# Layer stack: pooling mixer, attention, gated convolution, and feed-forward blocks

A Trainium2 kernel in raw Bass, and a series of changes to it. Each change is traced through the code, then its result is given.

The kernel keeps the activations in SBUF and streams weights through four `raw` slots with DMAs issued by SP. ACT and DVE split operands into a high and a low part, and in `three` the PE forms a product from three matmuls into PSUM. In the convolution stage the 31 taps of each of eight channel blocks are shared out: the PE takes the first ones as diagonal matmuls on shifted copies of `hc`, GpSimd adds up products, and the DVE does "own" taps with their running sum in `taps` and "late" taps on top of the PE's bank. DVE iteration `c` evicts the second half of channel `c`, writes `hc`, runs own taps of `c` and late taps of `c - 1` with the eviction of the first half of `c + 1` among them, and then collects `c - 1`. Counting semaphores such as `acc_free`, `hc_ready`, `conv_done` and `hv_ready` order the engines.

## The inputs

The reference program's inputs, by name, type and shape:

~~~text
x: float32 [1, 512, 1024]
pool_w: float32 [1, 4, 256, 256]
pool_b: float32 [1, 4, 256]
pool_scale: float32 [1, 1024]
attn_w_qkv: float32 [1, 1024, 1536]
attn_b_qkv: float32 [1, 1536]
attn_sinks: float32 [1, 16]
attn_w_o: float32 [1, 1024, 1024]
norm_mix: float32 [2, 1024]
norm_ffn: float32 [2, 1024]
ffn_w_in: float32 [2, 1024, 5632]
ffn_conv_w: float32 [2, 3, 5632]
ffn_conv_b: float32 [2, 5632]
ffn_w_out: float32 [2, 2816, 1024]
norm_f: float32 [1024]
mix_norm_2: float32 [1, 1024]
mlp_norm_2: float32 [1, 1024]
mlp_w1_2: float32 [1, 1024, 4096]
mlp_w2_2: float32 [1, 4096, 1024]
a_w_in_2: float32 [1, 1024, 2048]
a_b_in_2: float32 [1, 2048]
a_conv_w_2: float32 [1, 31, 1024]
a_conv_b_2: float32 [1, 1024]
a_ln_g_2: float32 [1, 1024]
a_ln_b_2: float32 [1, 1024]
a_w_out_2: float32 [1, 1024, 1024]
a_b_out_2: float32 [1, 1024]
b_w_in_2: float32 [0, 1024, 3072]
b_conv_w_2: float32 [0, 3, 1024]
b_w_out_2: float32 [0, 1024, 1024]
c_w_qkv_2: float32 [0, 1024, 3072]
c_q_norm_2: float32 [0, 64]
c_k_norm_2: float32 [0, 64]
c_w_f_2: float32 [0, 1024, 16]
c_b_f_2: float32 [0, 16]
c_w_out_2: float32 [0, 1024, 1024]
d_w_in_2: float32 [0, 1024, 3072]
d_w_g1_2: float32 [0, 1024, 16]
d_w_g2_2: float32 [0, 16, 512]
d_b_g_2: float32 [0, 512]
d_o_norm_2: float32 [0, 256]
d_w_out_2: float32 [0, 1024, 1024]
~~~

## The kernel

This version passes the check below. Parts that the changes do not touch are left out, as marked.

~~~python
from contextlib import ExitStack
import numpy as np
import concourse.bass as bass
from concourse import mybir
F32 = mybir.dt.float32
F32R = mybir.dt.float32r
ALU = mybir.AluOpType
ACT = mybir.ActivationFunctionType
AX_X = mybir.AxisListType.X
P = 128
D = 1024
T = 512
C = D // P
NBLK = T // P
EPS = 1e-6
WINDOWS = (2, 4, 8, 16)
PAD = max(WINDOWS)
HEADS, KV, HD = 16, 4, 64
REP = HEADS // KV
FF_PAIRS = 2816 // P
FF_PARTS = (8, 8, 6)
MLP_PARTS = (8, 8, 8, 8)
TAPS = 31
PE_TAPS = (8, 6, 6, 8, 8, 8, 14, 18)
SHIFTS = 2
GROUP = P // SHIFTS
GATE_AT = 8
DIAGS = 3
POOL_TAPS = (11, 11, 11, 11, 11, 10, 9, 5)
LATE_TAPS = (0, 6, 10, 12, 12, 13, 8, 0)
LATE_START = (2, 2, 2, 0, 0, 0, 0, 6)
PARTS = 6
SLOTS = 4
AHEAD = 3
KT = 8
MASKED = -1.0e30
OVERLAY = 17584
MIX_STEPS = 16
VEC_PARTS = [("pool_b", C), ("pool_scale", C), ("g_mix0", C), ("g_mix1", C), ("g_ffn0", C), ("g_ffn1", C),
             ("g_final", C), ("g_mix2", C), ("g_mlp2", C), ("b_qkv", 12), ("b_in", 2 * C), ("conv_b", C),
             ("ln_g", C), ("ln_b", C), ("b_out", C), ("sinks", HEADS), ("glu", 2 * FF_PAIRS * 8),
             ("conv_w", C * TAPS)]
VEC = {}
_at = 0
for _name, _n in VEC_PARTS:
    VEC[_name] = _at
    _at += _n
VEC_COLS = _at
CST_DIST, CST_INV, CST_ID = 0, 2 * P, 2 * P + PAD
CST_COLS = CST_ID + P
SLOPE = [float(np.float32(2.0 ** (-8.0 / HEADS * (h + 1)))) for h in range(HEADS)]
QKV_ORDER = (8, 10, 0, 1, 2, 3, 9, 11, 4, 5, 6, 7)
FIRST_UNITS = 6
STEPS = [(pr, n, ih) for pr in range(2) for n in range(NBLK) for ih in range(2)]
QKV_SLOT_TILES, WO_SLOT_TILES = 7, 8
WO_SLOT = 7
WO_HALVES = [(kh, th, c) for kh in range(2) for th in range(2) for c in range(C)]
SPLIT_SLOT = {0: (9,), 1: (10,), 2: (11,), 4: (12,), 5: (13,), 6: (14,), 7: (15,), 12: (16,), 13: (17,), 14: (18,), 15: (19,)}
QKV_EVICT_SLOT = {1: 6, 3: 8}
QKV_EVICT_EARLY = {3: 7, 5: 9, 6: 10, 7: 11}
QKV_OUT_SLOT = {2: 6, 3: 7, 4: 8, 5: 9, 6: 10, 7: 11}
V1_SLOT = 4
HALF_SLOT = 16
class Phase:
    def __init__(self, name, weights, units, tiles, unit, chain):
        self.name, self.weights, self.units, self.tiles = name, weights, units, tiles
        self.unit, self.chain = unit, chain
        self.end_chain = chain + (2 * units if name == "pool" else units)
def plan(w):
    phases, unit, chain = {}, 0, 0
    def add(name, weights, units, tiles):
        nonlocal unit, chain
        phases[name] = ph = Phase(name, weights, units, tiles, unit, chain)
        unit, chain = unit + units, ph.end_chain
# ... lines 75 to 93 left out
def row(t, c):
    if isinstance(c, int):
        return t[:, c, :]
    return t[:, bass.ds(c, 1), :].rearrange("p o n -> p (o n)")
def col(t, e):
    return t[:, e:e + 1] if isinstance(e, int) else t[:, bass.ds(e, 1)]
# ... lines 100 to 110 left out
def build(nc, xT, vec_in, cst_in, w_in, out):
    ph, UNITS, CHAINS = plan(w_in)
    order = list(ph.values())
    with ExitStack() as ctx:
        def sb(name, shape, dt=F32, scope=ctx):
            return scope.enter_context(nc.sbuf_tensor(name, shape, dt))
        def sem(name):
            return ctx.enter_context(nc.semaphore(name))
# ... lines 119 to 173 left out
        bank = [ctx.enter_context(nc.psum_tensor(f"bank{b}", [P, T], F32)) for b in range(8)]
# ... lines 175 to 209 left out
        act_lo = sem("act_lo")
        qkv_ready = sem("qkv_ready")
        vT_done = sem("vT_done")
        v_ready = sem("v_ready")
        scores_done = sem("scores_done")
        wo_done = sem("wo_done")
        wo_free = sem("wo_free")
        q_scales = sem("q_scales")
        biased = sem("biased")
        max_steps = sem("max_steps")
        exp_done = sem("exp_done")
        den_steps = sem("den_steps")
        pT_done = sem("pT_done")
        pT_ready = sem("pT_ready")
        pv_done = sem("pv_done")
        p_scaled = sem("p_scaled")
        o_hi = sem("o_hi")
        o_lo = sem("o_lo")
        x2_ready = sem("x2_ready")
        sig_ready = sem("sig_ready")
        hc_ready = sem("hc_ready")
        hc_shifted = [sem(f"hc_shifted{b}") for b in range(2)]
        pairs_loaded = sem("pairs_loaded")
        diag_ready = sem("diag_ready")
        conv_done = sem("conv_done")
        tapped_ready = sem("tapped_ready")
        tapped_steps = sem("tapped_steps")
        tap_steps = sem("tap_steps")
        late_steps = sem("late_steps")
        own_added = sem("own_added")
        hv_ready = sem("hv_ready")
        mean_done = sem("mean_done")
        xc_ready = sem("xc_ready")
        xcsq_ready = sem("xcsq_ready")
        early_pair = sem("early_pair")
        late_sums = sem("late_sums")
        sqsum_done = sem("sqsum_done")
        ln_scaled = sem("ln_scaled")
        ln_silu = sem("ln_silu")
        ln_hi = sem("ln_hi")
        ln_lo = sem("ln_lo")
        stored = sem("stored")
        ident = cst[:, CST_ID:CST_ID + P]
        def v(name, e=0):
            return col(vec, VEC[name] + e)
        qb, qs = pbs, q_scale
        dist = cst[:, CST_DIST:CST_DIST + 2 * P]
        def o_at(t, s):
            pr, n, ih = STEPS[s]
            return t[:, 4 * pr:4 * pr + 4, n * P:(n + 1) * P].rearrange("p (h i) q -> p h i q", h=2)[:, :, ih, :]
        def wo_unit_end(j):
            return WO_HALVES[j][1] == 1 and WO_HALVES[j][2] % 2 == 1
        def wo_ends(j):
            return sum(wo_unit_end(i) for i in range(j + 1))
        def wait_wo_evicted(eng, j):
            if wo_unit_end(j):
                eng.wait_ge(acc_free, ph["wo"].chain + wo_ends(j))
            else:
                eng.wait_ge(wo_free, j + 1 - wo_ends(j))
        def square_of(c):
            return sq[:, c] if c < 2 else tmp[:, c - 2] if c < 6 else gate[:, c - 6]
        on = slice(PAD, PAD + P + PAD)
        NORMS = ["pool", "ffn0", "qkv", "ffn1", "ain", "mlp"]
        GAIN = {"pool": "g_mix0", "ffn0": "g_ffn0", "qkv": "g_mix1", "ffn1": "g_ffn1", "mlp": "g_mlp2"}
        X = {"ffn0": 0, "qkv": C, "ffn1": 2 * C, "ain": 4 * C, "mlp": 5 * C}
        SS = {"ffn0": 1, "qkv": 10, "ffn1": 19, "ain": 36, "mlp": 36 + 17}
        SQ = {"ffn0": 0, "qkv": 8, "ffn1": 16, "ain": 32, "mlp": 48}
        ND = {"ffn0": 0, "qkv": 1, "ffn1": 2, "ain": 3, "mlp": 5}
        RR = {"pool": 0, "ffn0": 1, "qkv": 2, "ffn1": 3, "ain": 4, "mlp": 7}
# ... lines 279 to 288 left out
        def used(unit):
            return 2 * unit + 2 if isinstance(unit, int) and unit < 4 else unit + 5
        def loads(base, i, k):
            return 16 * (i + (base + k) // SLOTS + 1)
        block = ctx.enter_context(nc.Block())
        @block.sync
        def _(sp):
# ... lines 296 to 312 left out
            def load_qkv(p, e):
                sp.wait_ge(lo_done, p.unit + e - SLOTS + 1)
                sp.dma_start(raw[:, e % SLOTS, :], p.weights[QKV_ORDER[e]]).then_inc(w_loaded[e % SLOTS], 16)
            def load_wo(p, e):
                kh, c = e // SLOTS, 2 * (e % SLOTS)
                sp.wait_ge(lo_done, p.unit + e - SLOTS + 1)
                sp.dma_start(raw[:, e % SLOTS, :].rearrange("p (c n) -> p c n", c=2),
                             p.weights[c:c + 2, :, 4 * kh * P:4 * (kh + 1) * P].rearrange("c p n -> p c n"))\
                    .then_inc(w_loaded[e % SLOTS], 16)
            def load_pairs():
                w, i = VEC["conv_w"], CST_ID
                for s in range(SHIFTS):
                    rows = slice(s * GROUP, (s + 1) * GROUP)
                    sp.dma_start(pair_id[rows, :], cst_in[0:GROUP, i:i + GROUP]).then_inc(pairs_loaded, 16)
                    for g in range(SHIFTS):
                        n = C * TAPS - s
                        sp.dma_start(pair_w[rows, g, 0:n], vec_in[g * GROUP:(g + 1) * GROUP, w + s:w + s + n])\
                            .then_inc(pairs_loaded, 16)
            def shift_hc(c):
                n = PE_TAPS[c] - SHIFTS + T
                sp.wait_ge(hc_ready, c + 2)
                if c >= 2:
                    sp.wait_ge(conv_done, c - 1)
                for g in range(SHIFTS):
                    for s in range(SHIFTS):
                        sp.dma_start(shifted[s * GROUP:(s + 1) * GROUP, c % 2, g, 0:n],
                                     hc[g * GROUP:(g + 1) * GROUP, c % 2, s:s + n]).then_inc(hc_shifted[c % 2], 16)
            def load_conv_stage():
                ain, aout = ph["ain"], ph["aout"]
                shifts = {min(2 * c + KT - 1, 2 * C + SLOTS): c for c in range(C)}
                for n in range(ain.units + aout.units):
                    p, e = (ain, n) if n < ain.units else (aout, n - ain.units)
                    load(p, e // SLOTS, e % SLOTS)
                    if n in shifts:
                        shift_hc(shifts[n])
            for p in order:
                if p.name in ("qkv", "wo"):
                    if p.name == "qkv":
                        load_pairs()
                    for e in range(p.units):
                        (load_qkv if p.name == "qkv" else load_wo)(p, e)
                elif p.name == "ain":
                    load_conv_stage()
                elif p.name != "aout":
                    run(sp, lambda i: [load(p, i, k) for k in range(SLOTS)], p.units // SLOTS)
            last = ph["mlp_down3"]
            for c in range(C):
                sp.wait_ge(acc_free, last.chain + c + 1)
                sp.dma_start(out[:, c, :], res[:, c, :]).then_inc(stored, 16)
            sp.wait_ge(stored, 16 * C)
        @block.gpsimd
        def _(pool):
# ... lines 365 to 382 left out
            for s in range(len(STEPS)):
# ... lines 384 to 386 left out
                nc.gpsimd.tensor_tensor(a, a, stat[:, 5, s, :].rearrange("p (i o) -> p i o", o=1)
                                        .broadcast_to([P, REP, 2 * P - k0]), ALU.mult).then_inc(p_scaled, 1)
            for m in range(2 * C):
                at = slice(m // C * 2 * P, (m // C + 1) * 2 * P)
# ... lines 391 to 396 left out
            for c in range(C):
                if c >= 2:
                    pool.wait_ge(hv_ready, c - 1)
                for k in range(1, POOL_TAPS[c]):
                    a = tapped[:, made % PARTS, :] if k == 1 else prod[:, c % 2, :]
# ... lines 402 to 408 left out
            pool.wait_ge(xcsq_ready, 4)
            nc.gpsimd.tensor_tensor(square_of(2), square_of(2), square_of(3), ALU.add).then_inc(early_pair, 1)
            add_squares("mlp")
        @block.tensor
        def _(pe):
            def three(out_, hi, lo, mh, ml, first, last):
                nc.tensor.matmul(out_, hi, mh, start=first, stop=False)
                nc.tensor.matmul(out_, hi, ml, start=False, stop=False)
                return nc.tensor.matmul(out_, lo, mh, start=False, stop=last)
            def chain(p, i, k, hi, lo):
                chain_no = p.chain + SLOTS * i + k
                pe.wait_ge(lo_done, p.unit + SLOTS * i + k + 1)
                pe.wait_ge(acc_free, chain_no - 3)
                for t in range(p.tiles):
                    w = slice(t * P, (t + 1) * P)
# ... lines 424 to 426 left out
            def first_chains(name, norm_name, n=2):
                p = ph[name]
                pe.wait_ge(lo_done, p.unit + n)
                pe.wait_ge(acc_free, p.chain + n - 4)
                for t in range(C):
                    if t == C - 2:
# ... lines 433 to 442 left out
            def sum_features(name, which=0):
                adds = 17 if name in ("ain", "ffn1") else 9
                pe.wait_ge(ssum_ready, SS[name] + adds)
                if which == 0:
                    pe.wait_ge(rms_ready, RR[name])
                nc.tensor.matmul(norm[which][:], ones[:], ssum[:, which, :], start=True, stop=True)\
                    .then_inc(norm_done, 1)
# ... lines 450 to 459 left out
            def down(name, buf, acts_before):
                p = ph[name]
                pe.wait_ge(act_lo, acts_before + p.tiles)
                run(pe, lambda i: [chain(p, i, k, ahi[:, buf], alo[:, buf]) for k in range(SLOTS)],
                    C // SLOTS)
            def feed_forward(kind, parts):
                for q in range(len(parts)):
                    project(f"{kind}_up{q}", kind if q == 0 else None)
                    if q:
                        down(f"{kind}_down{q - 1}", (q - 1) % 2, act0[f"{kind}_up{q - 1}"])
                q = len(parts) - 1
                down(f"{kind}_down{q}", q % 2, act0[f"{kind}_up{q}"])
            def project_pooled(g):
                pe.wait_ge(x_in[g], 16)
                pe.wait_ge(lo_done, g + 1)
                for h in range(2):
                    n = 2 * g + h
                    if n >= 4:
                        pe.wait_ge(acc_free, n - 3)
                    for e in range(2):
                        b = 2 * h + e
# ... lines 481 to 492 left out
            def window_mean(c):
                g, o = divmod(c, 2)
                if o == 0:
                    pe.wait_ge(acc_free, 2 * g + 2)
                if c >= 4:
                    pe.wait_ge(pooled, c - 3)
# ... lines 499 to 522 left out
            def keys(n):
                return P if n == 0 else 0
# ... lines 525 to 571 left out
            def qkv_tile(x):
                u, t = FIRST_UNITS + x // C, x % C
                k, w = u % SLOTS, slice(t * P, (t + 1) * P)
                if t == 0:
                    pe.wait_ge(lo_done, p.unit + u + 1)
                    pe.wait_ge(acc_free, p.chain + u - 1)
                mm = three(acc[u % 2][:], whi[:, k, w], wlo[:, k, w], xh[:, t, :], xl[:, t, :], t == 0, t == C - 1)
                if t == C - 1:
                    mm.then_inc(chain_done, 1)
            def wo_tile(x):
# ... lines 582 to 588 left out
                if t == 0:
                    pe.wait_ge(lo_done, unit + 1)
                    pe.wait_ge(o_lo, 8 * kh + 4 * th + 4)
                    if j < 2:
                        pe.wait_ge(acc_free, wo.chain - 1 + j)
                    elif last_pass and c in (2, 3):
                        pe.wait_ge(biased, REP * len(STEPS))
                    else:
                        wait_wo_evicted(pe, j - 4 if last_pass and c >= 4 else j - 2)
                mm = three(at[:, 0:2 * P], whi[:, k, w], wlo[:, k, w], ohi[:, 4 * kh + t, tok_],
                           olo[:, 4 * kh + t, tok_], t == 0, t == 3)
# ... lines 600 to 602 left out
            def dense(s):
                if s < WO_SLOT:
                    for _, x in zip(range(QKV_SLOT_TILES), qkv_left):
                        qkv_tile(x)
                else:
                    for _ in range(WO_SLOT_TILES):
                        wo_tile(next(wo_left))
# ... lines 610 to 616 left out
            chain(p, 1, 1, xh, xl)
            for s in range(last + 4):
                if s == 0:
                    dense(s)
                if s <= last:
                    scores(s)
                if 0 <= s - 2 <= last:
                    transposes(s - 2)
                if s == V1_SLOT:
                    value_transposes(1)
                if s >= 3:
                    values(s - 3)
                if s:
                    dense(s)
            for x in wo_left:
                wo_tile(x)
            wait_wo_evicted(pe, len(WO_HALVES) - 3)
            feed_forward("ffn1", FF_PARTS)
            p = ph["ain"]
            def convolve(c):
                b = c % 2
                pe.wait_ge(hc_shifted[b], 16 * SHIFTS * SHIFTS * (c // 2 + 1))
                pe.wait_ge(diag_ready, c + 1)
                if c >= 2:
                    pe.wait_ge(hv_ready, c - 1)
                pairs = PE_TAPS[c] // SHIFTS
                for q in range(pairs):
                    for g in range(SHIFTS):
                        mm = nc.tensor.matmul(bank[6 + b][g * GROUP:(g + 1) * GROUP, :], dg[:, c % DIAGS, q, g, :],
                                              shifted[:, b, g, SHIFTS * q:SHIFTS * q + T],
                                              start=(q == 0), stop=(q == pairs - 1))
                mm.then_inc(conv_done, 1)
            def feature_sum(c):
                if c == 0:
                    pe.wait_ge(rms_ready, RR["ain"] + 2)
                pe.wait_ge(hv_ready, c + 1)
                mm = nc.tensor.matmul(norm[0][:], ones[:], hv[:, c, :], start=(c == 0), stop=(c == C - 1))
                if c == C - 1:
                    mm.then_inc(mean_done, 1)
            for c in range(C):
                if c == 0:
                    first_chains("ain", "ain")
                for k in (2 * (c % 2), 2 * (c % 2) + 1) if c else ():
# ... lines 660 to 672 left out
            pe.wait_ge(lo_done, p.unit + 2)
            pe.wait_ge(acc_free, p.chain - 2)
            for t in range(C):
                pe.wait_ge(ln_lo, t + 1)
# ... lines 677 to 686 left out
        def _(act):
# ... lines 688 to 712 left out
            def root(name, which=0):
                act.wait_ge(norm_done, ND[name] + 1)
                nc.scalar.activation(rms[:], norm[which][:], ACT.Sqrt, scale=1.0 / D, bias=eps[:, 0:1])\
                    .then_inc(rms_ready, 1)
            def finish(name, norm_name, reads_done):
                p = ph[name]
                def step(i):
                    for k in range(SLOTS):
                        split_hi(p.unit, i, k + AHEAD)
                        act.wait_ge(acc_free, p.chain + SLOTS * i + k + 1)
                        prepare(norm_name, SLOTS * i + k, k % 2, reads_done)
                run(act, step, C // SLOTS)
            def plain(name, peel_last=False):
                p = ph[name]
                run(act, lambda i: [split_hi(p.unit, i, k + AHEAD) for k in range(SLOTS)], p.units // SLOTS,
                    peel_last=peel_last)
            def ffn_up(name, layer, buf, first, buffer_free):
                p = ph[name]
                pair_base, act_base, q0 = pair0[name], act0[name], pair0[name] % FF_PAIRS
                def step(i):
                    for b in range(2):
                        pair = pair_base + 2 * i + b
                        for j in range(2):
# ... lines 736 to 739 left out
                            par = VEC["glu"] + ((layer * FF_PAIRS + q0) * 2 + k) * 4 + 16 * i
                            act.wait_ge(acc_free, p.chain + SLOTS * i + k + 1)
                            act.wait_ge(vec_loaded, 16)
                            nc.scalar.activation(tmp[:, k, :], u[:, k, 2:2 + T], ACT.Identity,
# ... lines 744 to 765 left out
            def feed_forward(kind, parts, layer, next_norm):
                n = len(parts)
                for q in range(n):
                    up = f"{kind}_up{q}"
                    free = ph[f"{kind}_down{q - 2}"].end_chain if q >= 2 else ph[up].chain
                    if kind == "mlp":
                        mlp_up(up, q % 2, kind if q == 0 else None, free)
                    else:
                        ffn_up(up, layer, q % 2, kind if q == 0 else None, free)
                    if q:
                        plain(f"{kind}_down{q - 1}")
                if next_norm:
                    finish(f"{kind}_down{n - 1}", next_norm, ph[f"{kind}_up{n - 1}"].end_chain)
                else:
                    plain(f"{kind}_down{n - 1}", peel_last=True)
# ... lines 781 to 791 left out
            def square(c):
                if c % 2 == 0:
                    act.wait_ge(x_in[c // 2], 16)
                nc.scalar.activation(square_of(c), res[:, c, :], ACT.Square).then_inc(squared, 1)
            def weigh_pooled(g):
                act.wait_ge(w_loaded[g], 16)
                nc.scalar.activation(wg[:, g, 0, :].rearrange("p (o n) -> p o n", o=2),
                                     raw[:, g, 0:4 * P].rearrange("p (o t n) -> p o t n", o=2, t=2)[:, :, 0, :],
                                     ACT.Copy, scale=v("g_mix0", 2 * g)).then_inc(hi_done, 1)
            def bias_residual(c):
                act.wait_ge(chain_done, 2 * (c // 2) + 2)
                nc.scalar.activation(res[:, c, :], res[:, c, :], ACT.Identity, bias=col(pbs, c))\
                    .then_inc(res_biased, 1)
            def weigh_mixed(b):
                nc.scalar.activation(mixed[:, b], mix[:, 1 if b == 0 else 0], ACT.Copy, scale=rinv4[:, b:b + 1])\
                    .then_inc(mixed_act, 1)
# ... lines 808 to 833 left out
            def qkv_out(u):
                m = QKV_ORDER[u]
                act.wait_ge(acc_free, p.chain + u + 1)
                if m < C:
                    act.wait_ge(q_scales, 2)
# ... lines 839 to 843 left out
            def copy_v(pr):
                act.wait_ge(vT_done, pr + 1)
                nc.scalar.activation(vt[:, :, pr, :], bank[7][:].rearrange("p (n d) -> p n d", n=NBLK),
                                     ACT.Copy).then_inc(v_ready, 1)
# ... lines 848 to 863 left out
            def out_hi(s):
                act.wait_ge(pv_done, s + 1)
                nc.scalar.activation(o_at(ohi, s), bank[6][:, 0:2 * P].rearrange("p (j q) -> p j q", j=2), ACT.Copy)\
                    .then_inc(o_hi, 1)
            def prepare_half(m):
                th, c = divmod(m, C)
                at = slice(th * 2 * P, (th + 1) * 2 * P)
                wait_wo_evicted(act, len(WO_HALVES) - 2 * C + m)
                act.wait_ge(ssum_ready, SS["ffn1"] + m)
                act.wait_ge(chain_done, ph["qkv"].end_chain)
# ... lines 874 to 907 left out
            def diagonals(c):
                if c >= DIAGS:
                    act.wait_ge(conv_done, c - DIAGS + 1)
                if c == 0:
                    act.wait_ge(pairs_loaded, 16 * SHIFTS * (SHIFTS + 1))
                for q in range(PE_TAPS[c] // SHIFTS):
                    e = c * TAPS + SHIFTS * q
# ... lines 915 to 972 left out
        def _(dve):
            V = nc.vector
            def split_lo(base, i, k, tiles=KT):
                if isinstance(i, int) and base + SLOTS * i + k >= UNITS:
                    return
                s = k % SLOTS
                dve.wait_ge(hi_done, base + SLOTS * i + k + 1)
                V.tensor_tensor(wlo[:, s, 0:tiles * P], raw[:, s, 0:tiles * P],
                                whi[:, s, 0:tiles * P].bitcast(F32), ALU.subtract).then_inc(lo_done, 1)
            def prepare(name, c):
                gain = col(gfm, c) if name == "ain" else v(GAIN[name], c)
                dve.wait_ge(xh_ready, X[name] + c + 1)
                V.scalar_tensor_tensor(row(xl, c), row(res, c), gain, row(xh, c).bitcast(F32),
                                       op0=ALU.mult, op1=ALU.subtract).then_inc(xl_ready, 1)
            def invert(name, k0):
                dve.wait_ge(rms_ready, RR[name] + 1)
                V.reciprocal(rinv[:], rms[:]).then_inc(rinv_ready, 1)
                if name in SS:
                    V.memset(ssum[:], 0.0).then_inc(ssum_ready, 1)
                dve.wait_ge(rinv_ready, k0)
            def add_residual(p, i, k):
                c = SLOTS * i + k
                dve.wait_ge(chain_done, p.chain + c + 1)
                V.tensor_tensor(row(res, c), acc[k][:], row(res, c), ALU.add).then_inc(acc_free, 1)
            def finish(name, norm_name, out_bias=None):
                p = ph[name]
                def step(i):
                    for k in range(SLOTS):
                        c = SLOTS * i + k
                        if out_bias:
                            V.scalar_tensor_tensor(row(res, c), row(res, c), v("g_final", c), r1[:],
                                                   op0=ALU.mult, op1=ALU.mult).then_inc(x2_ready, 1)
                            dve.wait_ge(x2_ready, c + 1)
                            dve.wait_ge(chain_done, p.chain + c + 1)
                            V.scalar_tensor_tensor(row(res, c), acc[k][:], v(out_bias, c), row(res, c),
                                                   op0=ALU.add, op1=ALU.add).then_inc(acc_free, 1)
                        else:
                            add_residual(p, i, k)
# ... lines 1011 to 1015 left out
                def step(i):
                    for k in range(SLOTS):
                        split_lo(p.unit, i, k + AHEAD)
                        add_residual(p, i, k)
                run(dve, step, C // SLOTS, peel_last=peel_last)
            def ffn_up(name, layer, buf, first, rinv_count):
                p = ph[name]
                pair_base, act_base, q0 = pair0[name], act0[name], pair0[name] % FF_PAIRS
                def step(i):
                    for b in range(2):
# ... lines 1026 to 1030 left out
                        for j in range(2):
                            k = 2 * b + j
                            dve.wait_ge(chain_done, p.chain + SLOTS * i + k + 1)
                            V.tensor_tensor(u[:, k, 2:2 + T], acc[k][:], rinv[:], ALU.mult).then_inc(acc_free, 1)
                        for shift, done, before in ((1, tap1_done, tap2_done), (0, tap0_done, tap1_done)):
                            for j in range(2):
                                k = 2 * b + j
                                dve.wait_ge(before, 2 * pair + j + 1)
                                V.scalar_tensor_tensor(tmp[:, k, :], u[:, k, shift:shift + T],
                                                       col(vec, par + 4 * j + shift), tmp[:, k, :],
                                                       op0=ALU.mult, op1=ALU.add).then_inc(done, 1)
                        split_lo(p.unit, i, 2 * b + 1 + AHEAD)
                        dve.wait_ge(gate_ready, pair + 1)
# ... lines 1044 to 1050 left out
            def mlp_up(name, buf, first, rinv_count):
                p, act_base = ph[name], act0[name]
                def step(i):
                    for k in range(SLOTS):
# ... lines 1055 to 1058 left out
                        dve.wait_ge(chain_done, p.chain + SLOTS * i + k + 1)
                        V.tensor_tensor(u[:, k, 2:2 + T], acc[k][:], rinv[:], ALU.mult).then_inc(acc_free, 1)
                        dve.wait_ge(acc_free, p.chain + SLOTS * i + k + 1)
                        V.scalar_tensor_tensor(tmp[:, k, :], u[:, k, 2:2 + T], 0.0, u[:, k, 2:2 + T],
                                               op0=ALU.max, op1=ALU.mult).then_inc(prod_ready, 1)
                        dve.wait_ge(act_hi, a + 1)
                        V.tensor_tensor(row(alo[:, buf], SLOTS * i + k), tmp[:, k, :],
# ... lines 1066 to 1068 left out
            def feed_forward(kind, parts, layer, next_norm, rinv_count):
                n = len(parts)
                for q in range(n):
                    if kind == "mlp":
                        mlp_up(f"{kind}_up{q}", q % 2, kind if q == 0 else None, rinv_count)
                    else:
                        ffn_up(f"{kind}_up{q}", layer, q % 2, kind if q == 0 else None, rinv_count)
                    if q:
                        plain_down(f"{kind}_down{q - 1}")
                if next_norm:
                    finish(f"{kind}_down{n - 1}", next_norm)
                else:
                    plain_down(f"{kind}_down{n - 1}", peel_last=True)
# ... lines 1082 to 1101 left out
            V.tensor_tensor(gfm[:], vec[:, VEC["g_final"]:VEC["g_final"] + C],
                            vec[:, VEC["g_mix2"]:VEC["g_mix2"] + C], ALU.mult).then_inc(setup, 1)
            def weigh_pooled(g):
                dve.wait_ge(hi_done, g + 1)
                V.tensor_scalar(wg[:, g, 1, :].rearrange("p (o n) -> p o n", o=2),
                                raw[:, g, 0:4 * P].rearrange("p (o t n) -> p o t n", o=2, t=2)[:, :, 1, :],
                                v("g_mix0", 2 * g + 1), None, ALU.mult).then_inc(lo_done, 1)
            def pair_squares(g):
                dve.wait_ge(squared, 2 * g + 2)
                V.tensor_tensor(square_of(2 * g), square_of(2 * g), square_of(2 * g + 1), ALU.add)\
                    .then_inc(pair_summed, 1)
            def evict_pooled(n):
                g, h = divmod(n, 2)
                dve.wait_ge(chain_done, n + 1)
                V.tensor_copy(zT[:, g, 2 * h:2 * h + 2, :], acc[n % 4][:].rearrange("p (b d) -> p b d", b=2))\
                    .then_inc(acc_free, 1)
            def window_weights():
                dve.wait_ge(near_steps, 6)
                for g, win in enumerate(WINDOWS):
                    V.scalar_tensor_tensor(mix[:, 0, g, :], near[:, g + 1, on], 1.0 / win, near[:, 0, on],
                                           op0=ALU.mult, op1=ALU.subtract).then_inc(mix_steps, 1)
                for g, win in enumerate(WINDOWS):
                    e = win - 1
                    V.tensor_tensor(mix[:, 1, g, 0:e], near[:, g + 1, PAD:PAD + e], cst[:, CST_INV:CST_INV + e],
                                    ALU.mult).then_inc(mix_steps, 1)
                dve.wait_ge(mix_steps, 8)
                for g, win in enumerate(WINDOWS):
# ... lines 1129 to 1132 left out
            def weigh_mixed(b):
                V.tensor_scalar(mixed[:, b], mix[:, 0], rinv4[:, b:b + 1], None, ALU.mult).then_inc(mixed_dve, 1)
            def add_pooled(c):
                dve.wait_ge(mean_ready, c + 1)
                dve.wait_ge(res_biased, c + 1)
                V.scalar_tensor_tensor(res[:, c, :], bank[4 + c % 4][:], v("pool_scale", c), res[:, c, :],
                                       op0=ALU.mult, op1=ALU.add).then_inc(pooled, 1)
            weigh_pooled(0)
            weigh_pooled(1)
# ... lines 1142 to 1172 left out
            def qkv_evict(u):
                dve.wait_ge(chain_done, p.chain + u + 1)
                if u >= SLOTS:
                    dve.wait_ge(qkv_ready, u - SLOTS + 1)
                V.tensor_tensor(tmp[:, u % SLOTS, :], acc[u % SLOTS if u < FIRST_UNITS else u % 2][:], rinv[:],
                                ALU.mult).then_inc(acc_free, 1)
            def front(s):
                pr, n, ih = STEPS[s]
# ... lines 1181 to 1194 left out
                sinks = vec[:, at:at + 8].rearrange("p (h i) -> p h i", h=2)[:, :, 2 * ih:2 * ih + 2]
                V.tensor_scalar(stat[:, 1, s, :], stat[:, 0, s, :], -1.0, None, ALU.mult).then_inc(max_steps, 1)
                V.tensor_tensor(stat[:, 2, s, :].rearrange("p (h i) -> p h i", h=2), sinks,
                                stat[:, 0, s, :].rearrange("p (h i) -> p h i", h=2), ALU.subtract).then_inc(max_steps, 1)
            def denominators(s):
                dve.wait_ge(exp_done, s + 1)
                V.tensor_tensor(stat[:, 4, s, :], stat[:, 3, s, :], stat[:, 4, s, :], ALU.add).then_inc(den_steps, 1)
                dve.wait_ge(den_steps, 2 * s + 1)
                V.reciprocal(stat[:, 5, s, :], stat[:, 4, s, :]).then_inc(den_steps, 1)
            def out_lo(s):
                dve.wait_ge(o_hi, s + 1)
                V.tensor_tensor(o_at(olo, s), bank[6][:, 0:2 * P].rearrange("p (j q) -> p j q", j=2),
                                o_at(ohi, s).bitcast(F32), ALU.subtract).then_inc(o_lo, 1)
            def prepare_half(m):
                th, c = divmod(m, C)
                at = slice(th * 2 * P, (th + 1) * 2 * P)
                dve.wait_ge(xh_ready, X["ffn1"] + m + 1)
                V.scalar_tensor_tensor(xl[:, c, at], res[:, c, at], v("g_ffn1", c), xh[:, c, at].bitcast(F32),
                                       op0=ALU.mult, op1=ALU.subtract).then_inc(xl_ready, 1)
            def wo_add(j):
                kh, th, c = WO_HALVES[j]
# ... lines 1216 to 1221 left out
                V.tensor_tensor(half, at[:, 0:2 * P], half, ALU.add)\
                    .then_inc(acc_free if wo_unit_end(j) else wo_free, 1)
            last = len(STEPS) - 1
            dve.wait_ge(vec_loaded, 16)
# ... lines 1226 to 1243 left out
                if s >= 3:
                    out_lo(s - 3)
                if s in QKV_EVICT_SLOT:
                    qkv_evict(QKV_EVICT_SLOT[s])
                for m in SPLIT_SLOT.get(s, ()):
                    split_lo(p.unit, 0, m)
                if s >= WO_SLOT:
                    wo_add(2 * (s - WO_SLOT))
                if s >= HALF_SLOT:
                    prepare_half(2 * (s - HALF_SLOT))
                    prepare_half(2 * (s - HALF_SLOT) + 1)
            wo_add(2 * (last + 3 - WO_SLOT) + 1)
            for m in range(2 * (last + 4 - HALF_SLOT), 2 * C):
                if m >= C:
                    wo_add(len(WO_HALVES) - 2 * C + m)
                    if m in (C + 1, C + 3, C + 5):
                        split_lo(wo.unit, 0, C + (m - C) // 2)
                prepare_half(m)
            feed_forward("ffn1", FF_PARTS, 1, "ain", 4)
            p = ph["ain"]
            V.memset(hc[:, :, 0:TAPS - 1], 0.0).then_inc(hc_ready, 1)
            def own_taps(c):
                return range(PE_TAPS[c] + POOL_TAPS[c], TAPS - LATE_TAPS[c])
            def late_taps(c):
                return range(TAPS - LATE_TAPS[c], TAPS)
            def own_tap(c, n, k):
                x, w = hc[:, c % 2, k:k + T], v("conv_w", c * TAPS + k)
                if n == 0:
                    V.tensor_scalar(taps[:], x, w, None, ALU.mult).then_inc(tap_steps, 1)
                    return
                dve.wait_ge(tap_steps, sum(len(own_taps(j)) for j in range(c)) + n)
                V.scalar_tensor_tensor(hv[:, c, :] if n == len(own_taps(c)) - 1 else taps[:], x, w, taps[:],
                                       op0=ALU.mult, op1=ALU.add).then_inc(tap_steps, 1)
            def late_tap(c, n, k):
                x, w, at = hc[:, c % 2, k:k + T], v("conv_w", c * TAPS + k), bank[6 + c % 2][:]
                if n == 0:
                    dve.wait_ge(conv_done, c + 1)
                else:
                    dve.wait_ge(late_steps, sum(LATE_TAPS[:c]) + n)
                V.scalar_tensor_tensor(at, x, w, at, op0=ALU.mult, op1=ALU.add).then_inc(late_steps, 1)
            def collect(c):
                part = prod[:, c % 2, :]
                dve.wait_ge(tapped_steps, sum(POOL_TAPS[:c + 1]) - c - 1)
                if own_taps(c):
                    dve.wait_ge(tap_steps, sum(len(own_taps(j)) for j in range(c + 1)))
                    V.tensor_tensor(hv[:, c, :], part, hv[:, c, :], ALU.add).then_inc(own_added, 1)
                    part = hv[:, c, :]
                    dve.wait_ge(own_added, sum(1 for j in range(c + 1) if own_taps(j)))
                dve.wait_ge(late_steps, sum(LATE_TAPS[:c + 1]))
                dve.wait_ge(conv_done, c + 1)
                V.tensor_tensor(hv[:, c, :], bank[6 + c % 2][:], part, ALU.add).then_inc(hv_ready, 1)
            def evict(c, j):
                k = 2 * (c % 2) + j
                dve.wait_ge(chain_done, p.chain + 2 * c + j + 1)
                if j and c:
                    dve.wait_ge(tap_steps, sum(len(own_taps(e)) for e in range(c)))
                V.tensor_tensor(taps[:] if j else tmp[:, k, :], acc[k][:], rinv[:], ALU.mult).then_inc(acc_free, 1)
            for c in range(C):
                b = c % 2
                if c == 0:
                    split_lo(p.unit, 0, AHEAD)
                    dve.wait_ge(norm_done, ND["ain"] + 2)
                    V.tensor_scalar(rinv[:], norm[0][:], EPS, None, ALU.mult).then_inc(rinv_ready, 1)
                    dve.wait_ge(rinv_ready, 5)
                    V.tensor_tensor(rinv[:], norm[1][:], rinv[:], ALU.add).then_inc(rinv_ready, 1)
                    V.memset(ssum[:], 0.0).then_inc(ssum_ready, 1)
                    dve.wait_ge(rms_ready, RR["ain"] + 1)
                    V.reciprocal(rinv[:], rms[:]).then_inc(rinv_ready, 1)
                    dve.wait_ge(rinv_ready, 7)
                    evict(0, 0)
                evict(c, 1)
                if 0 < c < C - 1:
                    split_lo(p.unit, 0, 2 * c + AHEAD)
                dve.wait_ge(sig_ready, c + 1)
                dve.wait_ge(acc_free, p.chain + 2 * c + 2)
                if c >= 2:
                    dve.wait_ge(tapped_ready, sum(POOL_TAPS[:c - 1]))
                    dve.wait_ge(conv_done, c - 1)
                V.scalar_tensor_tensor(hc[:, b, TAPS - 1:TAPS - 1 + T], taps[:], v("b_in", c),
                                       gate[:, b, :], op0=ALU.add, op1=ALU.mult).then_inc(hc_ready, 1)
                dve.wait_ge(hc_ready, c + 2)
                own, late = own_taps(c), late_taps(c - 1) if c else []
                rounds = max(len(own), LATE_START[c] + len(late))
                issued = [min(n, len(own)) + min(max(n - LATE_START[c], 0), len(late)) for n in range(rounds)]
                split_at = next(n for n in range(rounds) if issued[n] >= 2)
                gate_at = next((n for n in range(rounds) if issued[n] >= GATE_AT), rounds - 1)
                for n in range(rounds):
                    if n == split_at and c < C - 1:
                        split_lo(p.unit, 0, 2 * c + 1 + AHEAD)
                    if n == gate_at and c < C - 1:
                        evict(c + 1, 0)
                    if n < len(own):
                        own_tap(c, n, own[n])
                    if 0 <= n - LATE_START[c] < len(late):
                        late_tap(c - 1, n - LATE_START[c], late[n - LATE_START[c]])
                if c:
                    collect(c - 1)
            collect(C - 1)
            split_lo(p.unit, 0, 2 * C - 2 + AHEAD)
            dve.wait_ge(mean_done, 1)
            for c in range(C):
                V.scalar_tensor_tensor(hv[:, c, :], norm[0][:], -1.0 / D, hv[:, c, :],
                                       op0=ALU.mult, op1=ALU.add).then_inc(xc_ready, 1)
            for n, (c, e) in enumerate(((4, 5), (6, 7), (4, 6))):
                dve.wait_ge(xcsq_ready, 6 if n == 0 else C)
                if n == 2:
                    dve.wait_ge(late_sums, 2)
                V.tensor_tensor(square_of(c), square_of(c), square_of(e), ALU.add).then_inc(late_sums, 1)
            split_lo(p.unit, 0, 2 * C - 1 + AHEAD)
            dve.wait_ge(rms_ready, RR["mlp"])
            V.reciprocal(rinv[:], rms[:]).then_inc(rinv_ready, 1)
            dve.wait_ge(rinv_ready, 8)
            for c in range(C):
                V.tensor_tensor(hv[:, c, :], hv[:, c, :], rinv[:], ALU.mult).then_inc(ln_scaled, 1)
                if c >= 2:
                    dve.wait_ge(ln_hi, c - 1)
# ... lines 1360 to 1369 left out
def _units(w):
    k, n = w.shape
    return np.ascontiguousarray(w.reshape(k // P, P, n // P, P).transpose(2, 1, 0, 3).reshape(n // P, P, k))
def _cols(v_):
    return v_.reshape(-1, P).T
def kernel(**inputs):
# ... lines 1376 to 1390 left out
    def by_head(t):
        return t.reshape(t.shape[:-1] + (HEADS, HD))[..., heads, :].reshape(t.shape)
# ... lines 1393 to 1423 left out
    aps = {k: nc.dram_tensor(k, t.shape, F32, kind="ExternalInput").ap() for k, t in arrays.items()}
    out = nc.dram_tensor("outT", (P, C, T), F32, kind="ExternalOutput").ap()
# ... lines 1426 to 1430 left out
~~~

## The check

Each version is built for the chip and then run in the instruction-level simulator with its race detector on. The run must end, and the outputs must be finite and agree with the reference within bounds. A version can fail by a data race (a PSUM bank conflict among them), a semaphore race, a deadlock, NaN or inf, wrong values, a read of memory that it has not written, or a refusal by the build. The simulator fills memory that was never written with NaN and refuses most reads of bytes that still belong to an earlier tile.

## Change 1, to the kernel above

~~~diff
--- before.py
+++ after.py
@@ -21,14 +21,13 @@
 FF_PARTS = (8, 8, 6)
 MLP_PARTS = (8, 8, 8, 8)
 TAPS = 31
-PE_TAPS = (8, 6, 6, 8, 8, 8, 14, 18)
+PE_TAPS = (10, 8, 8, 8, 8, 8, 14, 12)
 SHIFTS = 2
 GROUP = P // SHIFTS
-GATE_AT = 8
+GATE_AT = 5
 DIAGS = 3
-POOL_TAPS = (11, 11, 11, 11, 11, 10, 9, 5)
-LATE_TAPS = (0, 6, 10, 12, 12, 13, 8, 0)
-LATE_START = (2, 2, 2, 0, 0, 0, 0, 6)
+POOL_TAPS = (11, 11, 11, 11, 11, 11, 10, 5)
+LATE_TAPS = (4, 5, 6, 6, 6, 6, 0, 0)
 PARTS = 6
 SLOTS = 4
 AHEAD = 3
@@ -228,7 +227,7 @@
         x2_ready = sem("x2_ready")
         sig_ready = sem("sig_ready")
         hc_ready = sem("hc_ready")
-        hc_shifted = [sem(f"hc_shifted{b}") for b in range(2)]
+        hc_shifted = sem("hc_shifted")
         pairs_loaded = sem("pairs_loaded")
         diag_ready = sem("diag_ready")
         conv_done = sem("conv_done")
@@ -236,7 +235,6 @@
         tapped_steps = sem("tapped_steps")
         tap_steps = sem("tap_steps")
         late_steps = sem("late_steps")
-        own_added = sem("own_added")
         hv_ready = sem("hv_ready")
         mean_done = sem("mean_done")
         xc_ready = sem("xc_ready")
@@ -336,7 +334,7 @@
                 for g in range(SHIFTS):
                     for s in range(SHIFTS):
                         sp.dma_start(shifted[s * GROUP:(s + 1) * GROUP, c % 2, g, 0:n],
-                                     hc[g * GROUP:(g + 1) * GROUP, c % 2, s:s + n]).then_inc(hc_shifted[c % 2], 16)
+                                     hc[g * GROUP:(g + 1) * GROUP, c % 2, s:s + n]).then_inc(hc_shifted, 16)
             def load_conv_stage():
                 ain, aout = ph["ain"], ph["aout"]
                 shifts = {min(2 * c + KT - 1, 2 * C + SLOTS): c for c in range(C)}
@@ -635,7 +633,7 @@
             p = ph["ain"]
             def convolve(c):
                 b = c % 2
-                pe.wait_ge(hc_shifted[b], 16 * SHIFTS * SHIFTS * (c // 2 + 1))
+                pe.wait_ge(hc_shifted, 16 * SHIFTS * SHIFTS * (c + 1))
                 pe.wait_ge(diag_ready, c + 1)
                 if c >= 2:
                     pe.wait_ge(hv_ready, c - 1)
@@ -1262,6 +1260,7 @@
             feed_forward("ffn1", FF_PARTS, 1, "ain", 4)
             p = ph["ain"]
             V.memset(hc[:, :, 0:TAPS - 1], 0.0).then_inc(hc_ready, 1)
+            LATE_START = 2
             def own_taps(c):
                 return range(PE_TAPS[c] + POOL_TAPS[c], TAPS - LATE_TAPS[c])
             def late_taps(c):
@@ -1279,25 +1278,19 @@
                 if n == 0:
                     dve.wait_ge(conv_done, c + 1)
                 else:
-                    dve.wait_ge(late_steps, sum(LATE_TAPS[:c]) + n)
+                    dve.wait_ge(late_steps, sum(LATE_TAPS[:c]) + c + n)
                 V.scalar_tensor_tensor(at, x, w, at, op0=ALU.mult, op1=ALU.add).then_inc(late_steps, 1)
             def collect(c):
-                part = prod[:, c % 2, :]
                 dve.wait_ge(tapped_steps, sum(POOL_TAPS[:c + 1]) - c - 1)
-                if own_taps(c):
-                    dve.wait_ge(tap_steps, sum(len(own_taps(j)) for j in range(c + 1)))
-                    V.tensor_tensor(hv[:, c, :], part, hv[:, c, :], ALU.add).then_inc(own_added, 1)
-                    part = hv[:, c, :]
-                    dve.wait_ge(own_added, sum(1 for j in range(c + 1) if own_taps(j)))
-                dve.wait_ge(late_steps, sum(LATE_TAPS[:c + 1]))
+                dve.wait_ge(tap_steps, sum(len(own_taps(j)) for j in range(c + 1)))
+                V.tensor_tensor(hv[:, c, :], prod[:, c % 2, :], hv[:, c, :], ALU.add).then_inc(late_steps, 1)
+                dve.wait_ge(late_steps, sum(LATE_TAPS[:c + 1]) + c + 1)
                 dve.wait_ge(conv_done, c + 1)
-                V.tensor_tensor(hv[:, c, :], bank[6 + c % 2][:], part, ALU.add).then_inc(hv_ready, 1)
+                V.tensor_tensor(hv[:, c, :], bank[6 + c % 2][:], hv[:, c, :], ALU.add).then_inc(hv_ready, 1)
             def evict(c, j):
                 k = 2 * (c % 2) + j
                 dve.wait_ge(chain_done, p.chain + 2 * c + j + 1)
-                if j and c:
-                    dve.wait_ge(tap_steps, sum(len(own_taps(e)) for e in range(c)))
-                V.tensor_tensor(taps[:] if j else tmp[:, k, :], acc[k][:], rinv[:], ALU.mult).then_inc(acc_free, 1)
+                V.tensor_tensor(tmp[:, k, :], acc[k][:], rinv[:], ALU.mult).then_inc(acc_free, 1)
             for c in range(C):
                 b = c % 2
                 if c == 0:
@@ -1319,23 +1312,19 @@
                 if c >= 2:
                     dve.wait_ge(tapped_ready, sum(POOL_TAPS[:c - 1]))
                     dve.wait_ge(conv_done, c - 1)
-                V.scalar_tensor_tensor(hc[:, b, TAPS - 1:TAPS - 1 + T], taps[:], v("b_in", c),
+                V.scalar_tensor_tensor(hc[:, b, TAPS - 1:TAPS - 1 + T], tmp[:, 2 * b + 1, :], v("b_in", c),
                                        gate[:, b, :], op0=ALU.add, op1=ALU.mult).then_inc(hc_ready, 1)
                 dve.wait_ge(hc_ready, c + 2)
                 own, late = own_taps(c), late_taps(c - 1) if c else []
-                rounds = max(len(own), LATE_START[c] + len(late))
-                issued = [min(n, len(own)) + min(max(n - LATE_START[c], 0), len(late)) for n in range(rounds)]
-                split_at = next(n for n in range(rounds) if issued[n] >= 2)
-                gate_at = next((n for n in range(rounds) if issued[n] >= GATE_AT), rounds - 1)
-                for n in range(rounds):
-                    if n == split_at and c < C - 1:
-                        split_lo(p.unit, 0, 2 * c + 1 + AHEAD)
-                    if n == gate_at and c < C - 1:
-                        evict(c + 1, 0)
+                for n in range(max(len(own), len(late) + LATE_START)):
                     if n < len(own):
                         own_tap(c, n, own[n])
-                    if 0 <= n - LATE_START[c] < len(late):
-                        late_tap(c - 1, n - LATE_START[c], late[n - LATE_START[c]])
+                    if n == 2 and c < C - 1:
+                        split_lo(p.unit, 0, 2 * c + 1 + AHEAD)
+                    if n == GATE_AT and c < C - 1:
+                        evict(c + 1, 0)
+                    if 0 <= n - LATE_START < len(late):
+                        late_tap(c - 1, n - LATE_START, late[n - LATE_START])
                 if c:
                     collect(c - 1)
             collect(C - 1)
~~~

The change redistributes the taps between engines, counts `hc_shifted` on one semaphore instead of two, folds `own_added` into `late_steps`, moves the `j == 1` eviction from `taps` to `tmp`, and simplifies the tap loop. Two things are to be checked: whether each `late_steps` wait counts exactly the steps it depends on, and whether `hc_shifted` at `convolve(c)`'s threshold implies that all DMAs of `shift_hc(c)` have landed.

`late_tap(c, ...)` runs in iteration `c + 1`, and `collect(c - 1)` closes iteration `c`. Before `late_tap(c, n, ...)` the DVE has therefore issued `sum(LATE_TAPS[:c])` late taps, `c` first additions and `n` taps of its own. For `late_tap(1, 1, ...)` that is 4 + 1 + 1 = 6, the value waited for. `collect(1)` waits for 9 + 2 = 11, its own addition included. These counts are exact.

`shift_hc(c)` starts four DMAs of 16, and `convolve(0)` waits for `hc_shifted` at 64. `shift_hc(1)` waits only for `hc_ready` at 3, because its `conv_done` wait starts at `c >= 2`. The DVE's `hc` write for channel 1 has no `conv_done` wait either, and iteration 0 has no late taps. Eight DMAs can thus be in flight on one semaphore.

The Trainium skill, "DMA: Bandwidth & Descriptors", states that a later DMA's completions can fill an earlier one's count. Three copies of channel 0 and one of channel 1 also make 64, so the PE may pass while part of `shifted[:, 0]` is unwritten. Increment and wait race.

Verdict: it fails with a semaphore race.

Result: the version failed with a semaphore race.

~~~text
SemaphoreRace: SP (I-689) increments semaphore 159:hc_shifted from 64 to 80 and is not ordered after PE (I-4678)'s wait for it >= 64, which can be met by SP (I-680) (incremented it to 16), SP (I-681) (incremented it to 32), SP (I-682) (incremented it to 48), SP (I-683) (incremented it to 64) and also by SP (I-681) (incremented it to 32), SP (I-682) (incremented it to 48), SP (I-683) (incremented it to 64) and this update: on hardware the wait may pass after either.
~~~

## Change 2, to the kernel above

~~~diff
--- before.py
+++ after.py
@@ -26,8 +26,8 @@
 GROUP = P // SHIFTS
 GATE_AT = 8
 DIAGS = 3
-POOL_TAPS = (11, 11, 11, 11, 11, 10, 9, 5)
-LATE_TAPS = (0, 6, 10, 12, 12, 13, 8, 0)
+POOL_TAPS = (11, 11, 11, 10, 10, 10, 9, 5)
+LATE_TAPS = (0, 6, 10, 13, 13, 13, 8, 0)
 LATE_START = (2, 2, 2, 0, 0, 0, 0, 6)
 PARTS = 6
 SLOTS = 4
@@ -1295,9 +1295,7 @@
             def evict(c, j):
                 k = 2 * (c % 2) + j
                 dve.wait_ge(chain_done, p.chain + 2 * c + j + 1)
-                if j and c:
-                    dve.wait_ge(tap_steps, sum(len(own_taps(e)) for e in range(c)))
-                V.tensor_tensor(taps[:] if j else tmp[:, k, :], acc[k][:], rinv[:], ALU.mult).then_inc(acc_free, 1)
+                V.tensor_tensor(tmp[:, k, :], acc[k][:], rinv[:], ALU.mult).then_inc(acc_free, 1)
             for c in range(C):
                 b = c % 2
                 if c == 0:
@@ -1319,7 +1317,7 @@
                 if c >= 2:
                     dve.wait_ge(tapped_ready, sum(POOL_TAPS[:c - 1]))
                     dve.wait_ge(conv_done, c - 1)
-                V.scalar_tensor_tensor(hc[:, b, TAPS - 1:TAPS - 1 + T], taps[:], v("b_in", c),
+                V.scalar_tensor_tensor(hc[:, b, TAPS - 1:TAPS - 1 + T], tmp[:, 2 * b + 1, :], v("b_in", c),
                                        gate[:, b, :], op0=ALU.add, op1=ALU.mult).then_inc(hc_ready, 1)
                 dve.wait_ge(hc_ready, c + 2)
                 own, late = own_taps(c), late_taps(c - 1) if c else []
~~~

The change moves one tap each for channels 3 and 4 from `POOL_TAPS` to `LATE_TAPS`, and evicts the `j == 1` chain into `tmp` instead of `taps`, dropping its `tap_steps` wait. Two things are to be checked: whether `tmp[:, 2 * b + 1, :]` has no pending reader or writer when `evict` writes it, and whether the four tap ranges still cover every tap of each channel exactly once.

`evict(c, 1)` writes `tmp[:, 2 * (c % 2) + 1, :]`, and the `hc` write of the same iteration reads it behind `dve.wait_ge(acc_free, p.chain + 2 * c + 2)`. At that point exactly the two evictions of channels 0 to `c` have been issued, so the wait covers the write. Iteration `c + 2` reuses the slot after `dve.wait_ge(hc_ready, c + 2)` in iteration `c` saw that reader finish. Earlier stages' uses of `tmp` feed the norm sums that iteration 0 awaits at `dve.wait_ge(norm_done, ND["ain"] + 2)` before its first eviction. The dropped wait guarded `taps`, which `evict` no longer touches. `own_tap(c, 0, ...)` overwrites `taps` only after the `hc_ready` wait on an `hc` write queued behind the own taps of `c - 1`; the Trainium skill, "PSUM — Partial Sum Buffer", calls VectorE's queue strict FIFO.

`convolve` takes taps 0 to `PE_TAPS[c] - 1`, `own_taps` starts at `PE_TAPS[c] + POOL_TAPS[c]`, and `late_taps` starts where `own_taps` ends. Channels 3 and 4 give 8 + 10 + 0 + 13 = 31 with `own_taps` as `range(18, 18)`, and `collect` skips the own addition there. The other channels keep their sums of 31, so each tap is used once.

Verdict: it passes the check.

Result: the version passed the check.

## Change 3, on top of change 2

~~~diff
--- before.py
+++ after.py
@@ -21,14 +21,13 @@
 FF_PARTS = (8, 8, 6)
 MLP_PARTS = (8, 8, 8, 8)
 TAPS = 31
-PE_TAPS = (8, 6, 6, 8, 8, 8, 14, 18)
+PE_TAPS = (10, 8, 8, 8, 8, 8, 14, 12)
 SHIFTS = 2
 GROUP = P // SHIFTS
-GATE_AT = 8
+GATE_AT = 5
 DIAGS = 3
-POOL_TAPS = (11, 11, 11, 10, 10, 10, 9, 5)
-LATE_TAPS = (0, 6, 10, 13, 13, 13, 8, 0)
-LATE_START = (2, 2, 2, 0, 0, 0, 0, 6)
+POOL_TAPS = (11, 11, 11, 11, 11, 11, 10, 5)
+LATE_TAPS = (4, 5, 6, 6, 6, 6, 0, 0)
 PARTS = 6
 SLOTS = 4
 AHEAD = 3
@@ -236,7 +235,6 @@
         tapped_steps = sem("tapped_steps")
         tap_steps = sem("tap_steps")
         late_steps = sem("late_steps")
-        own_added = sem("own_added")
         hv_ready = sem("hv_ready")
         mean_done = sem("mean_done")
         xc_ready = sem("xc_ready")
@@ -1262,6 +1260,7 @@
             feed_forward("ffn1", FF_PARTS, 1, "ain", 4)
             p = ph["ain"]
             V.memset(hc[:, :, 0:TAPS - 1], 0.0).then_inc(hc_ready, 1)
+            LATE_START = 2
             def own_taps(c):
                 return range(PE_TAPS[c] + POOL_TAPS[c], TAPS - LATE_TAPS[c])
             def late_taps(c):
@@ -1279,19 +1278,15 @@
                 if n == 0:
                     dve.wait_ge(conv_done, c + 1)
                 else:
-                    dve.wait_ge(late_steps, sum(LATE_TAPS[:c]) + n)
+                    dve.wait_ge(late_steps, sum(LATE_TAPS[:c]) + c + n)
                 V.scalar_tensor_tensor(at, x, w, at, op0=ALU.mult, op1=ALU.add).then_inc(late_steps, 1)
             def collect(c):
-                part = prod[:, c % 2, :]
                 dve.wait_ge(tapped_steps, sum(POOL_TAPS[:c + 1]) - c - 1)
-                if own_taps(c):
-                    dve.wait_ge(tap_steps, sum(len(own_taps(j)) for j in range(c + 1)))
-                    V.tensor_tensor(hv[:, c, :], part, hv[:, c, :], ALU.add).then_inc(own_added, 1)
-                    part = hv[:, c, :]
-                    dve.wait_ge(own_added, sum(1 for j in range(c + 1) if own_taps(j)))
-                dve.wait_ge(late_steps, sum(LATE_TAPS[:c + 1]))
+                dve.wait_ge(tap_steps, sum(len(own_taps(j)) for j in range(c + 1)))
+                V.tensor_tensor(hv[:, c, :], prod[:, c % 2, :], hv[:, c, :], ALU.add).then_inc(late_steps, 1)
+                dve.wait_ge(late_steps, sum(LATE_TAPS[:c + 1]) + c + 1)
                 dve.wait_ge(conv_done, c + 1)
-                V.tensor_tensor(hv[:, c, :], bank[6 + c % 2][:], part, ALU.add).then_inc(hv_ready, 1)
+                V.tensor_tensor(hv[:, c, :], bank[6 + c % 2][:], hv[:, c, :], ALU.add).then_inc(hv_ready, 1)
             def evict(c, j):
                 k = 2 * (c % 2) + j
                 dve.wait_ge(chain_done, p.chain + 2 * c + j + 1)
@@ -1321,19 +1316,15 @@
                                        gate[:, b, :], op0=ALU.add, op1=ALU.mult).then_inc(hc_ready, 1)
                 dve.wait_ge(hc_ready, c + 2)
                 own, late = own_taps(c), late_taps(c - 1) if c else []
-                rounds = max(len(own), LATE_START[c] + len(late))
-                issued = [min(n, len(own)) + min(max(n - LATE_START[c], 0), len(late)) for n in range(rounds)]
-                split_at = next(n for n in range(rounds) if issued[n] >= 2)
-                gate_at = next((n for n in range(rounds) if issued[n] >= GATE_AT), rounds - 1)
-                for n in range(rounds):
-                    if n == split_at and c < C - 1:
-                        split_lo(p.unit, 0, 2 * c + 1 + AHEAD)
-                    if n == gate_at and c < C - 1:
-                        evict(c + 1, 0)
+                for n in range(max(len(own), len(late) + LATE_START)):
                     if n < len(own):
                         own_tap(c, n, own[n])
-                    if 0 <= n - LATE_START[c] < len(late):
-                        late_tap(c - 1, n - LATE_START[c], late[n - LATE_START[c]])
+                    if n == 2 and c < C - 1:
+                        split_lo(p.unit, 0, 2 * c + 1 + AHEAD)
+                    if n == GATE_AT and c < C - 1:
+                        evict(c + 1, 0)
+                    if 0 <= n - LATE_START < len(late):
+                        late_tap(c - 1, n - LATE_START, late[n - LATE_START])
                 if c:
                     collect(c - 1)
             collect(C - 1)
~~~

The change redistributes the taps, makes `LATE_START` a constant 2 and `GATE_AT` 5, replaces the computed issue points with fixed rounds, and counts `collect`'s first addition on `late_steps`. Two things are to be checked: whether every `c < C - 1` has a round `n == GATE_AT` so that `evict(c + 1, 0)` is issued, and whether the `late_steps` thresholds include exactly the earlier late taps and `collect` additions.

Own taps number 6, 7, 6, 6, 6, 6, 7 for channels 0 to 6, and iteration `c` has 0, 4, 5, 6, 6, 6, 6 late taps of channel `c - 1`. `range(max(len(own), len(late) + LATE_START))` therefore gives 6, 7, 7, 8, 8, 8, 8 rounds. Every one contains `n == 2` and `n == 5`, so the loop issues `split_lo` and `evict(c + 1, 0)` once each per iteration below `C - 1`.

`collect(c - 1)` closes iteration `c`, and `late_tap(c, ...)` runs in iteration `c + 1`. Ahead of `late_tap(c, n, ...)` stand `sum(LATE_TAPS[:c])` late taps, `c` first additions and `n` late taps of channel `c` itself, which is its threshold. `collect(c)` waits for all late taps to channel `c` plus `c + 1` additions, its own last; for channel 7 that is 33 + 8 = 41, the total of all increments.

Channel 7 has 14 own taps, so every channel has at least six and the last writes `hv[:, c, :]`. The `tap_steps` wait in `collect` orders that write before the unconditional addition.

Verdict: it passes the check.

Result: the version passed the check.

## Change 4, on top of change 3

~~~diff
--- before.py
+++ after.py
@@ -24,7 +24,7 @@
 PE_TAPS = (10, 8, 8, 8, 8, 8, 14, 12)
 SHIFTS = 2
 GROUP = P // SHIFTS
-GATE_AT = 5
+GATE_AT = 6
 DIAGS = 3
 POOL_TAPS = (11, 11, 11, 11, 11, 11, 10, 5)
 LATE_TAPS = (4, 5, 6, 6, 6, 6, 0, 0)
~~~

The change raises `GATE_AT` from 5 to 6, so `evict(c + 1, 0)` is placed one round later in the tap loop. Two things are to be checked: whether the loop of every `c < C - 1` contains a round `n == GATE_AT`, and whether the own and late taps issued before `evict(c + 1, 0)` wait on nothing that needs that eviction's `acc_free` increment.

For `c == 0`, `own_taps(0)` is `range(21, 27)`, six taps, and `late` is `[]`. The loop `range(max(len(own), len(late) + LATE_START))` is `range(max(6, 2))`, so `n` runs from 0 to 5. No round has `n == 6`, and `evict(1, 0)` is never issued. Iterations 1 to 6 have 7, 7, 8, 8, 8, 8 rounds and do contain round 6.

The taps themselves wait on `tap_steps`, `late_steps` and `conv_done`, none of them on `acc_free`. The missing increment is felt in iteration 1. `evict(0, 0)`, `evict(0, 1)` and `evict(1, 1)` bring `acc_free` to `p.chain + 3`, while `dve.wait_ge(acc_free, p.chain + 2 * c + 2)` needs `p.chain + 4`.

The next increment, `evict(2, 0)`, stands in round 6 of that same iteration, behind the wait on the same engine. The DVE never writes `hc` for channel 1, so `hc_ready` stays at 2. SP waits for 3 in `shift_hc(1)`, and the PE in `convolve(1)` waits for SP's copies. The kernel deadlocks.

Verdict: it deadlocks.

Result: the version deadlocked.

~~~text
DeadlockException: Deadlock detected!
simulate(): machine quiescent with 18 timeline(s) still parked — deadlock:
  core 0 I-11214: parked on SemWait { wait: SyncWait { sync_type: semaphore, id: 114, ant_name: Some("acc_free"), wait_mode: sem_ge_imm, wait_value: Some(168), wait_reg: None }, receive_overhead_ns: 7 }
  core 0 I-11216: parked on DeviceAcquire { device: Engine { engine: DVE, component: WAIT_STAGE }, role: OTHER, parts: DeviceParts { mask: 65535, mode: 0 } }
  core 0 I-11218: parked on DeviceAcquire { device: Engine { engine: DVE, component: WAIT_STAGE }, role: OTHER, parts: DeviceParts { mask: 65535, mode: 0 } }
  core 0 I-11220: parked on DeviceAcquire { device: Engine { engine: DVE, component: WAIT_STAGE }, role: OTHER, parts: DeviceParts { mask: 65535, mode: 0 } }
[cut]
~~~

## Change 5, on top of change 2

~~~diff
--- before.py
+++ after.py
@@ -1321,19 +1321,15 @@
                                        gate[:, b, :], op0=ALU.add, op1=ALU.mult).then_inc(hc_ready, 1)
                 dve.wait_ge(hc_ready, c + 2)
                 own, late = own_taps(c), late_taps(c - 1) if c else []
-                rounds = max(len(own), LATE_START[c] + len(late))
-                issued = [min(n, len(own)) + min(max(n - LATE_START[c], 0), len(late)) for n in range(rounds)]
-                split_at = next(n for n in range(rounds) if issued[n] >= 2)
-                gate_at = next((n for n in range(rounds) if issued[n] >= GATE_AT), rounds - 1)
-                for n in range(rounds):
-                    if n == split_at and c < C - 1:
+                steps = [(own_tap, c, n, k) for n, k in enumerate(own)]
+                for n, k in enumerate(late):
+                    steps.insert(min(LATE_START[c] + 2 * n + 1, len(steps)), (late_tap, c - 1, n, k))
+                for n, (tap, e, m, k) in enumerate(steps):
+                    if n == 2 and c < C - 1:
                         split_lo(p.unit, 0, 2 * c + 1 + AHEAD)
-                    if n == gate_at and c < C - 1:
+                    if n == GATE_AT and c < C - 1:
                         evict(c + 1, 0)
-                    if n < len(own):
-                        own_tap(c, n, own[n])
-                    if 0 <= n - LATE_START[c] < len(late):
-                        late_tap(c - 1, n - LATE_START[c], late[n - LATE_START[c]])
+                    tap(e, m, k)
                 if c:
                     collect(c - 1)
             collect(C - 1)
~~~

The change replaces the rounds of own and late taps with one merged `steps` list, and issues `split_lo` at step 2 and `evict(c + 1, 0)` at step `GATE_AT`. Two things are to be checked: whether the `steps.insert` positions keep own and late taps in the order their `tap_steps` and `late_steps` waits assume, and whether `steps` is longer than `GATE_AT` for every `c < C - 1`.

Late tap `n` is inserted at `min(LATE_START[c] + 2 * n + 1, len(steps))`. The first term rises by two per tap and the cap is the end of the list, so each late tap lands behind the one before it, and insertion never swaps own taps. The `tap_steps` and `late_steps` waits see their steps in the assumed order.

For `c == 1`, `own_taps(1)` is `range(17, 25)`, eight taps, and `late_taps(0)` is empty because `LATE_TAPS[0]` is 0. `steps` has indices 0 to 7, while `GATE_AT` is 8, so `evict(2, 0)` is never issued. Lists 0 and 2 to 6 have 12, 10, 10, 13, 13, 13 entries.

In iteration 2, the evictions of channels 0 and 1 and `evict(2, 1)` bring `acc_free` to `p.chain + 5`. `dve.wait_ge(acc_free, p.chain + 2 * c + 2)` needs `p.chain + 6`. `evict(3, 0)` comes at step 8, behind this wait on the same engine. `hc_ready` stays at 3, SP waits for 4 in `shift_hc(2)`, and `convolve(2)` waits for `hc_shifted[0]` at 128 with 64 present. Nothing can move.

Verdict: it deadlocks.

Result: the version deadlocked.

~~~text
DeadlockException: Deadlock detected!
simulate(): machine quiescent with 6 timeline(s) still parked — deadlock:
  Core 0: DVE waits for an instruction of its own.
  The program has branches, so an instruction said to be still to come may never run.
  Core 0: DVE is stuck at I-11241 (EventSemaphore, just before kernel.py:1320): acc_free (Sem114) is 169 and must be >= 170. DVE I-11262 (TensorTensor, kernel.py:1298) would add 1, but comes 11 instructions after this wait, on the same engine; 53 more instructions would add to it.
  Core 0: SP is stuck at I-698 (EventSemaphore, just before kernel.py:338): hc_ready (Sem158) is 3 and must be >= 4. DVE I-11242 (TensorScalarPtr, kernel.py:1320) would add 1, but comes 1 instruction after I-11241, where DVE is stuck; 5 more instructions would add to it.
[cut]
~~~
